# A change to a kernel

A Trainium2 kernel in Tile. Each change is traced through the code before it is run; then its result is given, and at the end why.

## The inputs

From the reference program:

~~~python
D_MODEL = 1024
BATCH = 1
SEQ = 512
DEPTH = 2
N_MIXERS = 3
N_A = len(range(0, DEPTH, N_MIXERS))
N_B = len(range(1, DEPTH, N_MIXERS))
N_C = len(range(2, DEPTH, N_MIXERS))
RMS_EPS = 1e-6
D_FF = 2816
HEAD_DIM = 64
ROPE_DIM = HEAD_DIM // 4
ROPE_THETA = 500000.0
ATTN_SCALE = HEAD_DIM ** -0.5
MASK_NEG = -1e30
SSM_D_INNER = 2 * D_MODEL
SSM_HEAD_DIM = 64
SSM_HEADS = SSM_D_INNER // SSM_HEAD_DIM
SSM_GROUPS = 8
SSM_STATE = 128
SSM_CONV = 4
SSM_CHUNK = 128
SSM_CONV_DIM = SSM_D_INNER + 2 * SSM_GROUPS * SSM_STATE
SSM_IN_DIM = SSM_D_INNER + SSM_CONV_DIM + SSM_HEADS
SWA_HEADS = D_MODEL // HEAD_DIM
SWA_KV_HEADS = 4
SWA_WINDOW = 128
SWA_BLOCK = 128
SWA_QKV_DIM = (SWA_HEADS + 2 * SWA_KV_HEADS) * HEAD_DIM
NSA_HEADS = D_MODEL // HEAD_DIM
NSA_KV_HEADS = 4
NSA_CMP_LEN = 32
NSA_CMP_STRIDE = 16
NSA_CMP_HIDDEN = 256
NSA_SEL_BLOCK = 64
NSA_TOP_N = 8
NSA_WINDOW = 512
NSA_Q_BLOCK = 64
kernel_name = 'hybrid_ssd_swa_nsa_macaron'
_first_inputs = setup_inputs
~~~

The reference program's inputs, by name, type and shape:

~~~text
x: float32 [1, 512, 1024]
positions: int32 [1, 512]
ln_ffn1: float32 [2, 1024]
ffn1_w_in: float32 [2, 1024, 5632]
ffn1_w_out: float32 [2, 2816, 1024]
ln_mix: float32 [2, 1024]
ln_ffn2: float32 [2, 1024]
ffn2_w_in: float32 [2, 1024, 5632]
ffn2_w_out: float32 [2, 2816, 1024]
ssm_w_in: float32 [1, 1024, 6176]
ssm_conv_w: float32 [1, 4, 4096]
ssm_conv_b: float32 [1, 4096]
ssm_dt_bias: float32 [1, 32]
ssm_a_log: float32 [1, 32]
ssm_d: float32 [1, 32]
ssm_norm_w: float32 [1, 2048]
ssm_w_out: float32 [1, 2048, 1024]
swa_w_qkv: float32 [1, 1024, 1536]
swa_b_qkv: float32 [1, 1536]
swa_sinks: float32 [1, 16]
swa_w_o: float32 [1, 1024, 1024]
swa_b_o: float32 [1, 1024]
nsa_w_in: float32 [0, 1024, 2608]
nsa_pe_k: float32 [0, 32, 64]
nsa_k_w1: float32 [0, 2048, 256]
nsa_k_w2: float32 [0, 256, 64]
nsa_pe_v: float32 [0, 32, 64]
nsa_v_w1: float32 [0, 2048, 256]
nsa_v_w2: float32 [0, 256, 64]
nsa_w_o: float32 [0, 1024, 1024]
final_norm: float32 [1024]
~~~

## The kernel

This version passes the check below. Parts that the changes do not touch are left out, as marked.

~~~python
from contextlib import ExitStack
import numpy as np
import concourse.bacc as bacc
import concourse.bass as bass
import concourse.tile as tile
from concourse import mybir
from concourse._compat import with_exitstack
from concourse.bass_utils import run_bass_kernel_spmd
F32 = mybir.dt.float32
F32R = mybir.dt.float32r
I32 = mybir.dt.int32
AF = mybir.ActivationFunctionType
ALU = mybir.AluOpType
D = 1024
S = 512
KT = D // 128
DFF = 2816
FT = DFF // 128
EPS = 1e-6
# ... lines 20 to 26 stand in the diff
P_LN = 0
P_CW = P_LN + 56
P_CB = P_CW + 128
P_NW = P_CB + 32
P_BQ = P_NW + 16
P_BO = P_BQ + 12
P_DTB = P_BO + 8
P_AL = P_DTB + 32
P_D = P_AL + 32
# ... lines 36 to 50 stand in the diff
    plan = []
    def cols_over_k(w, ks, cols):
        plan.append((w, [rows(k) for k in ks], cols))
# ... lines 54 to 59 stand in the diff
            for ks in (range(0, 8), range(8, 16), range(16, 22)):
                cols_over_k(wo, ks, rows(m))
    def mamba():
        wi, wo = ("ssm_w_in", 0), ("ssm_w_out", 0)
# ... lines 64 to 90 stand in the diff
    mamba()
    ffn(2, 0)
    ffn(1, 1)
    swa()
    ffn(2, 1)
# ... lines 96 to 102 stand in the diff
    wpool = ctx.enter_context(tc.tile_pool(name="w", bufs=3))
    mpool = ctx.enter_context(tc.tile_pool(name="m", bufs=1))
    psum = ctx.enter_context(tc.tile_pool(name="ps", bufs=1, space=bass.MemoryType.PSUM))
    dram = ctx.enter_context(tc.tile_pool(name="scr", bufs=1, space=bass.MemoryType.DRAM))
    def m4(shape, dt=F32, name="m"):
        return mpool.tile(shape, dt, name=name, tag="m4", bufs=22)
    def t2(shape, dt=F32, name="t"):
        return mpool.tile(shape, dt, name=name, tag="t2", bufs=7)
    def sm(shape, dt=F32, name="s", bufs=3):
        return mpool.tile(shape, dt, name=name, tag="sm_" + name, bufs=bufs)
    def mm(shape, name="mm"):
        return psum.tile(shape, F32, name=name, tag="mm", bufs=4)
    def big(shape, name="big"):
        return psum.tile(shape, F32, name=name, tag="big", bufs=2)
    state = {"load": 0, "split": 0, "off": 0}
    raws, split = {}, {}
    def load_w():
        i = state["load"]
# ... lines 121 to 128 stand in the diff
        i = state["split"]
        if i >= len(WIDTHS):
            return
# ... lines 132 to 163 stand in the diff
    mask = cst[:, C_MASK:C_MASK + 256]
    one = cst[:, C_ONE:C_ONE + 1]
    def pcol(i):
        return par[:, i:i + 1]
    x = [None] * KT
    norm = {}
    def make_x(k, n):
        w = pcol(P_LN + n * 8 + k)
        if k == 0:
            norm["ss"] = sm([128, S], name="ss", bufs=1)
        if n < 6:
            xt = cpool.tile([128, 2, S], F32R, name=f"x{k}", tag=f"x{k}", bufs=1)
            act.activation(xt[:, 0, :], h[k], AF.Copy, scale=w)
            dve.scalar_tensor_tensor(xt[:, 1, :], h[k], w, xt[:, 0, :].bitcast(F32),
                                     op0=ALU.mult, op1=ALU.subtract)
        else:
            xt = cpool.tile([128, S], F32, name=f"y{k}", tag=f"x{k}", bufs=1)
            act.activation(xt, h[k], AF.Copy, scale=w)
        x[k] = xt
        ss = norm["ss"]
        if k == 0:
            act.activation(ss, h[k], AF.Square)
        else:
# ... lines 187 to 196 stand in the diff
        for _ in range(3):
# ... lines 198 to 219 stand in the diff
        pe.matmul(ps, wlo, xt[:, 0, :], start=False, stop=last)
    def project(eng=None):
        hi, lo = next_w(eng)
        ps = mm([128, S])
        for k in range(KT):
            sl = slice(k * 128, (k + 1) * 128)
# ... lines 226 to 236 stand in the diff
            dve.tensor_mul(t, pu, t)
            g = m4([128, 2, S], F32R, name="g")
            act.copy(g[:, 0, :], t)
# ... lines 240 to 260 stand in the diff
                mm3(ps, ws[j][0][:, sl], ws[j][1][:, sl], pair[j], j == 0, j == 1)
            if last and bias is not None:
                dve.scalar_tensor_tensor(h[m], ps, pcol(bias + m), h[m], op0=ALU.add, op1=ALU.add)
            else:
                dve.tensor_add(h[m], ps, h[m])
# ... lines 266 to 272 stand in the diff
            return [mm([128, n], name="psz") for _ in range(4)]
        dtt = sm(rowp, name="dtt", bufs=1)
        dtds = sm(rowp, name="dtds", bufs=1)
        acs = sm(rowp, name="acs", bufs=1)
        ee = sm(rowp, name="ee", bufs=1)
        cd = sm(rowp, name="cd", bufs=1)
        actr = dram.tile([128, 128], F32, name="actr")
        def z_evac(pz):
            zs = m4([128, 4, 256], name="zs")
            for c in range(4):
# ... lines 283 to 291 stand in the diff
            dve.scalar_tensor_tensor(tb, ta, -1.0, ta, op0=ALU.mult, op1=ALU.min)
            act.activation(tb, tb, AF.Exp)
            ea = sm([128, 32], name="ea", bufs=1)
            act.activation(ea, par[:, P_AL:P_AL + 32], AF.Exp)
            dve.tensor_scalar(tc_, tb, 2.0, None, op0=ALU.add)
            dve.reciprocal(tc_, tc_)
            dve.tensor_mul(tb, tb, tc_)
            dve.tensor_mul(tc_, tb, tb)
            dve.tensor_scalar(dtt, tc_, 1.0 / 15.0, None, op0=ALU.mult)
            for n in (13, 11, 9, 7, 5, 3):
                dve.scalar_tensor_tensor(dtt, dtt, 1.0 / n, tc_, op0=ALU.add, op1=ALU.mult)
            dve.scalar_tensor_tensor(dtt, dtt, 1.0, tb, op0=ALU.add, op1=ALU.mult)
            dve.tensor_scalar(ta, ta, 0.0, None, op0=ALU.max)
# ... lines 305 to 316 stand in the diff
            dve.tensor_sub(tb.rearrange(flat), pt[:, 1, 0:128], acs.rearrange(flat))
            act.activation(ee, acs, AF.Exp)
            act.activation(cd.rearrange(flat), pt[:, 1, 0:128], AF.Exp)
            act.activation(tb, tb, AF.Exp)
            dve.tensor_mul(dtds, dtt, tb)
        def conv(ps, t, out):
            xp = t2([128, S + 3], name="xp")
            pool.memset(xp[:, 0:3], 0.0)
            dve.tensor_mul(xp[:, 3:], ps, rbc)
            acc = t2([128, S], name="acc")
            act.activation(acc, xp[:, 0:S], AF.Copy, scale=pcol(P_CW + t * 4))
            for j in range(1, 4):
                dve.scalar_tensor_tensor(acc, xp[:, j:j + S], pcol(P_CW + t * 4 + j), acc,
                                         op0=ALU.mult, op1=ALU.add)
            act.activation(out, acc, AF.Silu, bias=pcol(P_CB + t))
        def per_head(v, g, c0=0, c1=4):
# ... lines 333 to 339 stand in the diff
                for c in range(2):
                    r0 = (2 * u + c) * HEADS + g * 4
                    nc.sync.dma_start(a[:, c].rearrange("p r l -> p (r l)"),
# ... lines 343 to 348 stand in the diff
                sl = slice(c * 128, (c + 1) * 128)
                pe.matmul(pc[:, c, :], bc[:, 0, sl], bc[:, 1, sl], start=True, stop=True)
            dve.tensor_mul(cb[:, 0:4, :], pc, tri.unsqueeze(1).to_broadcast([128, 4, 128]))
            pb = mm([128, 4, 128], name="psbt")
# ... lines 353 to 380 stand in the diff
                pe.matmul(pst, cb[:, 4 + c, :], xds[:, c, :], start=True, stop=True)
                if c == 0:
                    act.copy(st[:, 0, :], pst)
# ... lines 384 to 398 stand in the diff
            sg = sm([128, 4], name="sg")
            for c in range(4):
                act.activation(xtok[:, c, :], y[:, c, :], AF.Square, accum_out=sg[:, c:c + 1])
# ... lines 402 to 411 stand in the diff
                    pe.transpose(pt[:, c * 128:(c + 1) * 128], y[:, c, j * 128:(j + 1) * 128], ident)
                yt = m4([128, 2, S], F32R, name="yt")
                w = pcol(P_NW + 2 * g + j)
# ... lines 415 to 462 stand in the diff
        ang = t2([128, S], name="ang")
        dve.tensor_copy(ang, pi32)
        dve.tensor_scalar(ang, ang, cst[:, C_INVF:C_INVF + 1], None, op0=ALU.mult)
        big_ = 12582912.0
        pieces = [6.25, 17.0 / 512.0]
        rest = 2 * np.pi - sum(pieces)
        p3 = round(rest * 2 ** 22) / 2 ** 22
        pieces += [p3, float(np.float32(rest - p3))]
        for mult in (4096.0, 1.0):
            n = t2([128, S], name="n")
            dve.tensor_scalar(n, ang, float(1.0 / (2 * np.pi * mult)), None, op0=ALU.mult)
            dve.tensor_scalar(n, n, big_, None, op0=ALU.add)
            dve.tensor_scalar(n, n, big_, None, op0=ALU.subtract)
            for p in pieces:
                dve.scalar_tensor_tensor(ang, n, -p * mult, ang, op0=ALU.mult, op1=ALU.add)
        pi = 3.1415925
        dve.tensor_scalar(ang, ang, pi, -pi, op0=ALU.min, op1=ALU.max)
        sn = sm([128, S], name="sn", bufs=1)
        cs = sm([128, S], name="cs", bufs=1)
        act.activation(sn, ang, AF.Sin)
        act.activation(cs, ang, AF.Sin, scale=0.5)
        act.activation(cs, cs, AF.Square)
        dve.tensor_scalar(cs, cs, -2.0, 1.0, op0=ALU.mult, op1=ALU.add)
# ... lines 486 to 497 stand in the diff
            return t
        def rope(t):
            s = t2([128, S], name="sh")
# ... lines 501 to 507 stand in the diff
            mx = sm([128, 2, 4], name="mx")
            nm = sm([128, 2, 4], name="nm")
# ... lines 510 to 521 stand in the diff
                    pe.matmul(pss[:, i, o:], q[hs, i * 128:(i + 1) * 128], kT[kv][hs, k0:(i + 1) * 128],
                              start=True, stop=True)
                for i in range(4):
                    o = 128 if i == 0 else 0
                    dve.tensor_tensor_reduce(lg[:, i, o:], pss[:, i, o:], mask[:, o:], scale=0.125,
                                             scalar=-3.0e38, op0=ALU.add, op1=ALU.max,
                                             accum_out=mx[:, a, i:i + 1])
                dve.tensor_scalar(nm[:, a, :], mx[:, a, :], sink, -1.0, op0=ALU.max, op1=ALU.mult)
                act.activation(es[:, a, :], nm[:, a, :], AF.Exp, bias=sink)
                for i in range(4):
                    o = 128 if i == 0 else 0
                    act.activation(lg[:, i, o:], lg[:, i, o:], AF.Exp, bias=nm[:, a, i:i + 1],
# ... lines 534 to 550 stand in the diff
            yt = m4([128, 2, S], F32R, name="ot")
# ... lines 552 to 574 stand in the diff
    mamba(2)
    ffn(3)
    cs, sn = rope_tables()
# ... lines 578 to 587 stand in the diff
    c[:, C_ID:C_ID + 128] = np.eye(128)
    c[:, C_TRI:C_TRI + 128] = i[:, None] <= i[None, :]
    c[127, C_SEL:C_SEL + 128] = 1.0
    kk = np.arange(256)
    ok = (kk[None, :] > i[:, None]) & (kk[None, :] <= i[:, None] + 128)
    c[:, C_MASK:C_MASK + 256] = np.where(ok, 0.0, -1e30)
    inv = np.float32(500000.0) ** (-np.arange(0, 16, 2, dtype=np.float32) / np.float32(16))
    for base in (0, 64):
        c[base:base + 16, C_INVF] = np.concatenate([inv, inv])
# ... lines 597 to 600 left out
def kernel(x, positions, ln_ffn1, ffn1_w_in, ffn1_w_out, ln_mix, ln_ffn2, ffn2_w_in, ffn2_w_out,
# ... lines 602 to 606 left out
    off = 0
    for (name, layer), rws, cols in weight_plan():
        w = a[name][layer]
        if len(cols) == cols[-1] - cols[0] + 1 and np.all(np.diff(cols) == 1):
            part = np.stack([w[r][:, cols[0]:cols[-1] + 1] for r in rws], 1)
        else:
            part = np.stack([w[r][:, cols] for r in rws], 1)
        flat[off:off + part.size] = part.ravel()
        off += part.size
    def as_cols(v):
        return v.reshape(-1, 128).T
    def as_rows(v):
        return np.broadcast_to(v[None, :], (128, v.shape[0]))
    ln = [a["ln_ffn1"][0], a["ln_mix"][0], a["ln_ffn2"][0], a["ln_ffn1"][1], a["ln_mix"][1], a["ln_ffn2"][1],
# ... lines 621 to 627 stand in the diff
                                    as_cols(a["swa_b_o"][0]), as_rows(a["ssm_dt_bias"][0]),
                                    as_rows(a["ssm_a_log"][0]), as_rows(a["ssm_d"][0]), as_rows(sk)], axis=1))
    assert params.shape == (128, NPAR) and params.dtype == np.float32
    arrays = {
        "xT": np.ascontiguousarray(a["x"][0].T),
        "pos": np.ascontiguousarray(np.broadcast_to(a["positions"][0][None, :], (128, S))),
        "wflat": flat,
        "params": params,
        "consts": shape_consts(),
    }
# ... lines 638 to 645 stand in the diff
~~~

## The check

Each version is built for the chip and then run in the instruction-level simulator with its race detector on. The run must end, and the outputs must be finite and agree with the reference within bounds. A version can fail by a data race, a semaphore race, a deadlock, NaN or inf, wrong values, a read of memory that it has not written, or a refusal by the build. The simulator fills memory that was never written with NaN and refuses most reads of bytes that still belong to an earlier tile. Tile gives a tile its slot at its first write; tiles of one tag take their slots in the order in which the code first writes them, while other ready work may be reordered; a deadlock over slots is found when the kernel is built.

## Change 1, to the kernel above

~~~diff
--- before.py
+++ after.py
@@ -20,7 +20,6 @@
 NG = 8
 HEADS = 32
 CHUNKS = S // 128
-LAG = 2
 C_ID, C_TRI, C_SEL, C_MASK = 0, 128, 256, 384
 C_INVF, C_SGN, C_ONE = 640, 641, 642
 NCONST = 643
@@ -36,15 +35,32 @@
 P_SK = P_D + 32
 NPAR = P_SK + 16
 QHEADS = [(t, t + 4) if t < 4 else (t + 4, t + 8) for t in range(8)]
-SWA_ORDER = ["k0", "v0", "q0", "q1", "A0", "q2", "A1", "q3", "A2", "k1", "v1", "A3", "q4", "O0", "q5", "A4",
-             "q6", "A5", "q7", "O1", "A6", "A7", "O2", "O3"]
+def mamba_order():
+    o = ["z0", "d0", "B0", "e0", "C0", "X0", "h0", "Y0", "a0"]
+    for g in range(NG - 1):
+        n = g + 1
+        q = [f"O{g - 2}:{i}" for i in range(4)] if g >= 2 else [None] * 4
+        o += [f"z{n}", f"b{g}", f"B{n}", f"c{g}", q[0], q[1], f"C{n}", f"f{g}", f"h{n}", q[2], q[3], f"X{n}",
+              f"Y{n}", f"a{n}", f"g{g}"]
+    e = NG - 1
+    o += [f"O{e - 2}:0", f"O{e - 2}:1", f"b{e}", f"O{e - 2}:2", f"c{e}", f"O{e - 2}:3", f"f{e}",
+          f"O{e - 1}:0", f"O{e - 1}:1", f"O{e - 1}:2", f"O{e - 1}:3", f"g{e}",
+          f"O{e}:0", f"O{e}:1", f"O{e}:2", f"O{e}:3"]
+    return [t for t in o if t]
+MAMBA_ORDER = mamba_order()
+SWA_ORDER = """K0 V0 Q0 v0 Q1 a0 Q2 b0 a1 Q3 b1 c0 a2 K1 b2 c1 d0 a3 V1 b3 c2 d1 Q4 c3 d2 v1 O0:0 O0:1 Q5 d3 a4 Q6 b4 a5
+O0:2 O0:3 Q7 b5 c4 a6 O1:0 O1:1 b6 c5 d4 a7 O1:2 O1:3 b7 c6 d5 O2:0 O2:1 c7 d6 O2:2 O2:3 d7 O3:0 O3:1 O3:2 O3:3
+""".split()
+def parse(tok):
+    n, _, q = tok[1:].partition(":")
+    return tok[0], int(n), int(q or 0)
 def rows(k):
     return np.arange(k * 128, (k + 1) * 128)
 def qkv_cols(name):
     t = int(name[1:])
-    if name[0] == "q":
+    if name[0] == "Q":
         return np.concatenate([np.arange(64) + h * 64 for h in QHEADS[t]])
-    return np.arange(128) + 1024 + (256 if name[0] == "v" else 0) + t * 128
+    return np.arange(128) + 1024 + (256 if name[0] == "V" else 0) + t * 128
 def o_rows(t):
     return np.concatenate([np.arange(64) + h * 64 for h in QHEADS[t]])
 def weight_plan():
@@ -54,6 +70,10 @@
     def ffn(which, layer):
         wi, wo = (f"ffn{which}_w_in", layer), (f"ffn{which}_w_out", layer)
         for i in range(FT):
+            if (which, layer, i) == (1, 0, 0):
+                for k in range(0, KT, 2):
+                    cols_over_k(wi, (k, k + 1), np.concatenate([rows(0), DFF + rows(0)]))
+                continue
             cols_over_k(wi, range(KT), rows(i))
             cols_over_k(wi, range(KT), DFF + rows(i))
         for m in range(KT):
@@ -64,27 +84,27 @@
         def out(g):
             for j in range(2):
                 plan.append((wo, [rows(2 * g + j)], np.arange(D)))
-        for g in range(NG):
+        for tok in MAMBA_ORDER:
+            s, g, q = parse(tok)
             z = np.arange(256) + g * 256
-            if g == 0:
+            if tok == "z0":
                 zd = np.concatenate([z, 6144 + np.arange(32)])
                 for ks in (range(0, 3), range(3, 6), range(6, 8)):
                     cols_over_k(wi, ks, zd)
-            else:
+            elif s == "z":
                 for ks in (range(0, 4), range(4, 8)):
                     cols_over_k(wi, ks, z)
-            for c0 in (4096 + g * 128, 5120 + g * 128, 2048 + g * 256, 2048 + g * 256 + 128):
+            elif s in "BCXY":
+                c0 = {"B": 4096 + g * 128, "C": 5120 + g * 128, "X": 2048 + g * 256, "Y": 2176 + g * 256}[s]
                 cols_over_k(wi, range(KT), c0 + np.arange(128))
-            if g >= LAG:
-                out(g - LAG)
-        for g in range(NG - LAG, NG):
-            out(g)
+            elif s == "O" and q == 0:
+                out(g)
     def swa():
-        for s in SWA_ORDER:
-            if s[0] in "kvq":
-                cols_over_k(("swa_w_qkv", 0), range(KT), qkv_cols(s))
-            elif s[0] == "O":
-                u = int(s[1:])
+        for tok in SWA_ORDER:
+            s, u, q = parse(tok)
+            if s in "KVQ":
+                cols_over_k(("swa_w_qkv", 0), range(KT), qkv_cols(tok))
+            elif s == "O" and q == 0:
                 for t in (2 * u, 2 * u + 1):
                     plan.append((("swa_w_o", 0), [o_rows(t)], np.arange(D)))
     ffn(1, 0)
@@ -96,7 +116,7 @@
     return plan
 WIDTHS = [len(r) * len(c) for _, r, c in weight_plan()]
 @with_exitstack
-def trunk(ctx: ExitStack, tc: tile.TileContext, xT, pos, wflat, params, consts, outT):
+def trunk(ctx: ExitStack, tc: tile.TileContext, xT, pos, wflat, params, consts, out):
     nc = tc.nc
     act, dve, pool, pe = nc.scalar, nc.vector, nc.gpsimd, nc.tensor
     cpool = ctx.enter_context(tc.tile_pool(name="const", bufs=1))
@@ -121,8 +141,8 @@
         if i >= len(WIDTHS):
             return
         w, off = WIDTHS[i], state["off"]
-        r = wpool.tile([128, 1024], F32, name="wraw", tag="wraw", bufs=3)
-        nc.sync.dma_start(r[:, :w], wflat[off:off + 128 * w].rearrange("(p w) -> p w", w=w))
+        r = wpool.tile([128, 1024], F32R, name="wlo", tag="wlo", bufs=6)
+        nc.sync.dma_start(r[:, :w].bitcast(F32), wflat[off:off + 128 * w].rearrange("(p w) -> p w", w=w))
         raws[i] = r
         state["load"], state["off"] = i + 1, off + 128 * w
     def split_w(eng=None):
@@ -132,32 +152,38 @@
         while state["load"] <= i:
             load_w()
         w, r = WIDTHS[i], raws.pop(i)
-        hi = wpool.tile([128, 1024], F32R, name="whi", tag="whi", bufs=3)
-        lo = wpool.tile([128, 1024], F32R, name="wlo", tag="wlo", bufs=3)
-        act.copy(hi[:, :w], r[:, :w])
-        (eng or dve).tensor_sub(lo[:, :w], r[:, :w], hi[:, :w].bitcast(F32))
-        split[i] = (hi, lo)
+        hi = wpool.tile([128, 1024], F32R, name="whi", tag="whi", bufs=4)
+        if i < KT // 2:
+            dve.tensor_copy(hi[:, :w], r[:, :w].bitcast(F32))
+        else:
+            act.copy(hi[:, :w], r[:, :w].bitcast(F32))
+        (eng or dve).tensor_sub(r[:, :w], r[:, :w].bitcast(F32), hi[:, :w].bitcast(F32))
+        split[i] = (hi, r)
         state["split"] = i + 1
     used = [0]
     def next_w(eng=None):
         i = used[0]
         used[0] = i + 1
-        while state["split"] <= min(i + 1, len(WIDTHS) - 1):
+        while state["split"] <= min(i + 2, len(WIDTHS) - 1):
             split_w(eng)
-        while state["load"] <= min(i + 3, len(WIDTHS) - 1):
+        while state["load"] <= min(i + 4, len(WIDTHS) - 1):
             load_w()
         return split.pop(i)
     h = [cpool.tile([128, S], F32, name=f"h{k}") for k in range(KT)]
     cst = cpool.tile([128, NCONST], F32, name="cst")
     par = cpool.tile([128, NPAR], F32, name="par")
-    nc.scalar.dma_start(par, params)
+    nc.scalar.dma_start(par[:, 0:KT], params[:, 0:KT])
     for k in range(KT):
         nc.sync.dma_start(h[k], xT[k * 128:(k + 1) * 128, :])
-        if k == 0:
+        if k % 2 == 0:
             load_w()
-        if k == 1:
-            load_w()
-    nc.scalar.dma_start(cst, consts)
+    nc.sync.dma_start(cst, consts)
+    nc.sync.dma_start(par[:, KT:], params[:, KT:])
+    ones = cpool.tile([128, 128], F32R, name="ones")
+    pool.memset(ones.bitcast(F32), 1.0 / D)
+    warm = cpool.tile([128, 1], F32, name="warm")
+    pool.memset(warm, 0.0)
+    act.activation(warm, warm, AF.Silu)
     ident = cst[:, C_ID:C_ID + 128]
     tri = cst[:, C_TRI:C_TRI + 128]
     sel = cst[:, C_SEL:C_SEL + 128]
@@ -187,10 +213,10 @@
             sq = t2([128, S], name="sq")
             act.activation(sq, h[k], AF.Square)
             pool.tensor_add(ss, ss, sq)
-    def rsqrt(y, v, n):
-        sh = sm([128, n], I32, name=f"sh{n}")
-        xh = sm([128, n], name=f"xh{n}")
-        w = sm([128, n], name=f"rw{n}")
+    def rsqrt(y, v, n, alloc):
+        sh = alloc([128, n], I32, name=f"sh{n}")
+        xh = alloc([128, n], name=f"xh{n}")
+        w = alloc([128, n], name=f"rw{n}")
         dve.tensor_scalar(sh, v.bitcast(I32), 1, None, op0=ALU.logical_shift_right)
         dve.tensor_scalar(y.bitcast(I32), sh, -1, 0x5F3759DF, op0=ALU.mult, op1=ALU.add)
         dve.tensor_scalar(xh, v, -0.5, None, op0=ALU.mult)
@@ -198,22 +224,39 @@
             dve.tensor_mul(w, xh, y)
             dve.tensor_mul(w, w, y)
             dve.scalar_tensor_tensor(y, w, 1.5, y, op0=ALU.add, op1=ALU.mult)
-    def finish_norm():
-        ss = norm["ss"]
-        ps = big([128, 4], name="psn")
-        for c in range(4):
-            pe.matmul(ps[:, c:c + 1], ss[:, c * 128:(c + 1) * 128], one, start=True, stop=True)
-        v = sm([128, 4], name="nv")
+    def token_scale(parts, c0, n):
+        ps = mm([128, n], name="psn")
+        for c in range(n):
+            for j, ss in enumerate(parts):
+                pe.matmul(ps[:, c:c + 1], ss[:, (c0 + c) * 128:(c0 + c + 1) * 128], one,
+                          start=j == 0, stop=j == len(parts) - 1)
+        v = sm([128, n], name=f"nv{n}")
         dve.tensor_scalar(v, ps, EPS, None, op0=ALU.add)
-        rcol = sm([128, 4], name="rcol", bufs=2)
-        rsqrt(rcol, v, 4)
+        rcol = sm([128, n], name=f"rcol{n}", bufs=2)
+        rsqrt(rcol, v, n, sm)
+        return rcol
+    def spread(rcol):
         pb = big([128, S], name="psb")
         for c in range(4):
             pe.matmul(pb[:, c * 128:(c + 1) * 128], rcol[:, c:c + 1].to_broadcast([128, 128]), ident,
                       start=True, stop=True)
-        rbc = sm([128, S], name="rbc", bufs=2)
+        rbc = sm([128, S], name="rbc", bufs=1)
         act.copy(rbc, pb)
-        return rcol, rbc
+        return rbc
+    def row_scale():
+        ss = norm["ss"]
+        hi = t2([128, S], F32R, name="sshi")
+        lo = t2([128, S], F32R, name="sslo")
+        act.copy(hi, ss)
+        dve.tensor_sub(lo, ss, hi.bitcast(F32))
+        ps = big([128, S], name="psv")
+        pe.matmul(ps, ones, hi, start=True, stop=False)
+        pe.matmul(ps, ones, lo, start=False, stop=True)
+        v = t2([128, S], name="nvw")
+        dve.tensor_scalar(v, ps, EPS, None, op0=ALU.add)
+        rbc = sm([128, S], name="rbc", bufs=1)
+        rsqrt(rbc, v, S, t2)
+        return rbc
     def mm3(ps, whi, wlo, xt, first, last):
         pe.matmul(ps, whi, xt[:, 0, :], start=first, stop=False)
         pe.matmul(ps, whi, xt[:, 1, :], start=False, stop=False)
@@ -226,11 +269,22 @@
             mm3(ps, hi[:, sl], lo[:, sl], x[k], k == 0, k == KT - 1)
         return ps
     def ffn(nxt):
-        _, rbc = finish_norm()
         gs = []
         for i in range(FT):
-            pg = project()
-            pu = project()
+            if i == 0 and nxt == 1:
+                pg, pu = mm([128, S]), mm([128, S])
+                for k in range(KT):
+                    if k % 2 == 0:
+                        hi, lo = next_w()
+                    for j, ps in enumerate((pg, pu)):
+                        sl = slice((2 * (k % 2) + j) * 128, (2 * (k % 2) + j + 1) * 128)
+                        mm3(ps, hi[:, sl], lo[:, sl], x[k], k == 0, k == KT - 1)
+                rbc = spread(token_scale([norm["ss"]], 0, 4))
+            else:
+                pg = project()
+                if i == 0:
+                    rbc = row_scale()
+                pu = project()
             t = t2([128, S], name="t")
             dve.tensor_mul(t, pg, rbc)
             act.activation(t, t, AF.Silu)
@@ -240,21 +294,72 @@
             dve.tensor_sub(g[:, 1, :], t, g[:, 0, :].bitcast(F32))
             gs.append(g)
         for m in range(KT):
-            ps = mm([128, S])
-            f = 0
-            for n in (8, 8, 6):
-                hi, lo = next_w()
-                for k in range(n):
-                    sl = slice(k * 128, (k + 1) * 128)
-                    mm3(ps, hi[:, sl], lo[:, sl], gs[f], f == 0, f == FT - 1)
-                    f += 1
-            t = t2([128, S], name="t")
-            dve.scalar_tensor_tensor(t, ps, 0.5, rbc, op0=ALU.mult, op1=ALU.mult)
-            dve.tensor_add(h[m], h[m], t)
-            make_x(m, nxt)
-    def out_proj(pair, last, nxt, bias):
-        ws = [next_w(), next_w()]
-        for m in range(KT):
+            if nxt < 6 or m < KT - 1:
+                ps = mm([128, S])
+                f = 0
+                for n in (8, 8, 6):
+                    hi, lo = next_w()
+                    for k in range(n):
+                        sl = slice(k * 128, (k + 1) * 128)
+                        mm3(ps, hi[:, sl], lo[:, sl], gs[f], f == 0, f == FT - 1)
+                        f += 1
+                t = t2([128, S], name="t")
+                dve.scalar_tensor_tensor(t, ps, 0.5, rbc, op0=ALU.mult, op1=ALU.mult)
+                dve.tensor_add(h[m], h[m], t)
+                make_x(m, nxt)
+            else:
+                finish(m, [next_w() for _ in range(3)], gs, rbc)
+    def finish(m, ws, gs, rbc):
+        w = pcol(P_LN + 48 + m)
+        y = cpool.tile([128, S], F32, name=f"y{m}", tag=f"x{m}", bufs=1)
+        sq = t2([128, S], name="sq")
+        x[m] = y
+        half = S // 2
+        scales = []
+        for a in range(2):
+            ts = slice(a * half, (a + 1) * half)
+            ps = mm([128, half])
+            for f in range(FT):
+                hi, lo = ws[f // 8]
+                sl = slice(f % 8 * 128, (f % 8 + 1) * 128)
+                mm3(ps, hi[:, sl], lo[:, sl], gs[f][:, :, ts], f == 0, f == FT - 1)
+            t = t2([128, half], name="t")
+            dve.scalar_tensor_tensor(t, ps, 0.5, rbc[:, ts], op0=ALU.mult, op1=ALU.mult)
+            dve.tensor_add(h[m][:, ts], h[m][:, ts], t)
+            act.activation(sq[:, ts], h[m][:, ts], AF.Square)
+            act.activation(y[:, ts], h[m][:, ts], AF.Copy, scale=w)
+            if a == 1:
+                tr = [big([128, 2, 512], name="pso"), big([128, 2, 512], name="pso"),
+                      [mm([128, 512], name="pso2") for _ in range(2)], None]
+                for c in range(2):
+                    for k in range(KT):
+                        pe.transpose(tr[c][:, k // 4, k % 4 * 128:(k % 4 + 1) * 128],
+                                     x[k][:, c * 128:(c + 1) * 128], ident)
+            scales.append(token_scale([norm["ss"], sq], 2 * a, 2))
+        for c in range(CHUNKS):
+            r = scales[c // 2][:, c % 2:c % 2 + 1]
+            o = m4([128, 2, 512], name="out")
+            if c == 2:
+                for k in range(KT):
+                    pe.transpose(tr[2][k // 4][:, k % 4 * 128:(k % 4 + 1) * 128],
+                                 x[k][:, c * 128:(c + 1) * 128], ident)
+                act.activation(o[:, 0, :], tr[2][0], AF.Copy, scale=r)
+                dve.tensor_scalar(o[:, 1, :], tr[2][1], r, None, op0=ALU.mult)
+            else:
+                if c == 3:
+                    tr[3] = big([128, 2, 512], name="pso")
+                    for k in range(KT):
+                        pe.transpose(tr[3][:, k // 4, k % 4 * 128:(k % 4 + 1) * 128],
+                                     x[k][:, c * 128:(c + 1) * 128], ident)
+                act.activation(o[:, 0, :], tr[c][:, 0, :], AF.Copy, scale=r)
+                dve.tensor_scalar(o[:, 1, :], tr[c][:, 1, :], r, None, op0=ALU.mult)
+            nc.sync.dma_start(out[c * 128:(c + 1) * 128, :], o.rearrange("p a b -> p (a b)"))
+    out_w = {}
+    def out_proj(part, n, pair, last, nxt, bias):
+        if part == 0:
+            out_w[n] = [next_w(), next_w()]
+        ws = out_w[n]
+        for m in range(2 * part, 2 * part + 2):
             ps = mm([128, S])
             sl = slice(m * 128, (m + 1) * 128)
             for j in range(2):
@@ -266,7 +371,7 @@
             if last:
                 make_x(m, nxt)
     def mamba(nxt):
-        rcol, rbc = finish_norm()
+        rcol, rbc = None, None
         rowp = [128, CHUNKS, HEADS]
         flat = "p c h -> p (c h)"
         def z_tiles(n):
@@ -283,9 +388,9 @@
                 act.activation(zs[:, c, :], pz[c][:, 0:256], AF.Silu, scale=rcol[:, c:c + 1])
             return zs
         def steps(pz):
-            ta = sm(rowp, name="ta", bufs=1)
-            tb = sm(rowp, name="tb", bufs=1)
-            tc_ = sm(rowp, name="tc", bufs=1)
+            ta = t2(rowp, name="ta")
+            tb = t2(rowp, name="tb")
+            tc_ = t2(rowp, name="tc")
             for c in range(4):
                 dve.scalar_tensor_tensor(ta[:, c, :], pz[c][:, 256:288], rcol[:, c:c + 1],
                                          par[:, P_DTB:P_DTB + 32], op0=ALU.mult, op1=ALU.add)
@@ -305,12 +410,14 @@
             dve.scalar_tensor_tensor(dtt, dtt, 2.0, ta, op0=ALU.mult, op1=ALU.add)
             dve.scalar_tensor_tensor(ta, dtt, -1.0, ea.unsqueeze(1).to_broadcast(rowp),
                                      op0=ALU.mult, op1=ALU.mult)
+            return ta, tb
+        def steps_end(ta, tb):
             pa = big([128, 128], name="psa")
             pe.matmul(pa, tri, ta.rearrange(flat), start=True, stop=True)
             dve.tensor_copy(acs.rearrange(flat), pa)
             pt = big([128, 2, 512], name="pst")
             pe.transpose(pt[:, 0, 0:128], acs.rearrange(flat), ident)
-            at = sm([128, 128], name="at", bufs=1)
+            at = t2([128, 128], name="at")
             act.copy(at, pt[:, 0, 0:128])
             nc.sync.dma_start(actr, at)
             pe.matmul(pt[:, 1, 0:128], sel, acs.rearrange(flat), start=True, stop=True)
@@ -333,7 +440,7 @@
             return v[:, c0:c1, g * 4:(g + 1) * 4].unsqueeze(3).to_broadcast([128, c1 - c0, 4, 64])
         def heads(v):
             return v.rearrange("p c (r d) -> p c r d", r=4)
-        def ssd(g, bc, xc, zs):
+        def decay(g):
             ab = []
             for u in range(2):
                 a = m4([128, 2, 4, 128], name="abc")
@@ -343,6 +450,15 @@
                                       actr[r0:r0 + 4, :].rearrange("r l -> (r l)").unsqueeze(0)
                                       .to_broadcast([128, 512]))
                 ab.append(a)
+            for u in range(2):
+                for c in range(2):
+                    for r in range(4):
+                        i = g * 4 + r
+                        dve.tensor_scalar(ab[u][:, c, r, :], ab[u][:, c, r, :],
+                                          acs[:, 2 * u + c, i:i + 1], 0.0, op0=ALU.subtract, op1=ALU.min)
+                act.activation(ab[u], ab[u], AF.Exp)
+            return ab
+        def ssd(g, ab, bc, xc, zs, pairs):
             cb = m4([128, 8, 128], name="cb")
             pc = mm([128, 4, 128], name="psc")
             for c in range(4):
@@ -353,28 +469,24 @@
             for c in range(3):
                 pe.transpose(pb[:, c, :], bc[:, 0, c * 128:(c + 1) * 128], ident)
             act.copy(cb[:, 4:7, :], pb[:, 0:3, :])
+            yield
             px = big([128, 4, 256], name="psx")
             for c in range(4):
                 for j in range(2):
                     pe.transpose(px[:, c, j * 128:(j + 1) * 128], xc[:, j, c * 128:(c + 1) * 128], ident)
             xtok = m4([128, 4, 256], name="xtok")
             act.copy(xtok, px)
+            xds = m4([128, 4, 256], name="xds")
+            dve.tensor_mul(heads(xds[:, 0:3]), heads(xtok[:, 0:3]), per_head(dtds, g, 0, 3))
             xd = m4([128, 4, 256], name="xd")
             pool.tensor_mul(heads(xd), heads(xtok), per_head(dtt, g))
-            xds = m4([128, 4, 256], name="xds")
-            dve.tensor_mul(heads(xds[:, 0:3]), heads(xtok[:, 0:3]), per_head(dtds, g, 0, 3))
             y = m4([128, 4, 256], name="y")
             pool.tensor_mul(heads(y), heads(xtok), par[:, P_D + g * 4:P_D + g * 4 + 4].unsqueeze(1)
                             .unsqueeze(3).to_broadcast([128, 4, 4, 64]))
             for u in range(2):
-                for c in range(2):
-                    for r in range(4):
-                        i = g * 4 + r
-                        dve.tensor_scalar(ab[u][:, c, r, :], ab[u][:, c, r, :],
-                                          acs[:, 2 * u + c, i:i + 1], 0.0, op0=ALU.subtract, op1=ALU.min)
-                act.activation(ab[u], ab[u], AF.Exp)
                 dve.tensor_mul(ab[u], ab[u], cb[:, 2 * u:2 * u + 2, :].unsqueeze(2)
                                .to_broadcast([128, 2, 4, 128]))
+            yield
             st = m4([128, 3, 256], name="st")
             for c in range(3):
                 pst = mm([128, 256], name="psst")
@@ -384,15 +496,16 @@
                 else:
                     dve.tensor_mul(heads(st[:, c:c + 1, :]), heads(st[:, c - 1:c, :]), per_head(cd, g, c, c + 1))
                     dve.tensor_add(st[:, c, :], pst, st[:, c, :])
+            yield
             py = big([128, 4, 256], name="psy")
             for c in range(4):
                 for r in range(4):
                     sl = slice(r * 64, (r + 1) * 64)
                     pe.matmul(py[:, c, sl], ab[c // 2][:, c % 2, r, :], xd[:, c, sl], start=True, stop=True)
-            dve.tensor_add(y, py, y)
             po = big([128, 4, 256], name="pso")
             for c in range(1, 4):
                 pe.matmul(po[:, c, :], bc[:, 1, c * 128:(c + 1) * 128], st[:, c - 1, :], start=True, stop=True)
+            dve.tensor_add(y, py, y)
             dve.tensor_mul(heads(xds[:, 1:4]), heads(po[:, 1:4]), per_head(ee, g, 1, 4))
             dve.tensor_add(y[:, 1:4], y[:, 1:4], xds[:, 1:4])
             dve.tensor_mul(y, y, zs)
@@ -402,10 +515,10 @@
             v = sm([128, 4], name="gv")
             dve.tensor_scalar(v, sg, 1.0 / 256.0, EPS, op0=ALU.mult, op1=ALU.add)
             rn = sm([128, 4], name="rn")
-            rsqrt(rn, v, 4)
+            rsqrt(rn, v, 4, sm)
             for c in range(4):
                 dve.tensor_scalar(y[:, c, :], y[:, c, :], rn[:, c:c + 1], None, op0=ALU.mult)
-            pair = []
+            yield
             for j in range(2):
                 pt = mm([128, S], name="psyt")
                 for c in range(4):
@@ -415,48 +528,71 @@
                 act.activation(yt[:, 0, :], pt, AF.Copy, scale=w)
                 dve.scalar_tensor_tensor(yt[:, 1, :], pt, w, yt[:, 0, :].bitcast(F32),
                                          op0=ALU.mult, op1=ALU.subtract)
-                pair.append(yt)
-            return pair
-        pairs = []
-        for g in range(NG):
-            if g == 0:
-                pz = z_tiles(288)
-                for k0, n in ((0, 3), (3, 3), (6, 2)):
-                    hi, lo = next_w()
-                    for kk in range(n):
-                        k = k0 + kk
-                        sl = slice(kk * 288, (kk + 1) * 288)
-                        for c in range(4):
-                            ts = slice(c * 128, (c + 1) * 128)
-                            pe.matmul(pz[c], x[k][:, 0, ts], hi[:, sl], start=k == 0, stop=False)
-                            pe.matmul(pz[c], x[k][:, 0, ts], lo[:, sl], start=False, stop=False)
-                            pe.matmul(pz[c], x[k][:, 1, ts], hi[:, sl], start=False, stop=k == KT - 1)
-                zs = z_evac(pz)
-                steps(pz)
-            else:
-                pz = z_tiles(256)
-                for k0 in (0, 4):
-                    hi, lo = next_w(pool)
+                pairs.append(yt)
+            yield
+        def z_first():
+            nonlocal rcol, rbc
+            pz = z_tiles(288)
+            for k0, n in ((0, 3), (3, 3), (6, 2)):
+                if k0 == 6:
+                    rcol = token_scale([norm["ss"]], 0, 4)
+                    rbc = spread(rcol)
+                hi, lo = next_w()
+                for kk in range(n):
+                    k = k0 + kk
+                    sl = slice(kk * 288, (kk + 1) * 288)
                     for c in range(4):
                         ts = slice(c * 128, (c + 1) * 128)
-                        for kk in range(4):
-                            k = k0 + kk
-                            sl = slice(kk * 256, (kk + 1) * 256)
-                            pe.matmul(pz[c], x[k][:, 0, ts], hi[:, sl], start=k == 0, stop=False)
-                            pe.matmul(pz[c], x[k][:, 0, ts], lo[:, sl], start=False, stop=False)
-                            pe.matmul(pz[c], x[k][:, 1, ts], hi[:, sl], start=False, stop=k == KT - 1)
-                zs = z_evac(pz)
-            bc = m4([128, 2, S], name="bc")
-            xc = m4([128, 2, S], name="xc")
-            conv(project(), 16 + g, bc[:, 0, :])
-            conv(project(pool), 24 + g, bc[:, 1, :])
-            conv(project(), 2 * g, xc[:, 0, :])
-            conv(project(pool), 2 * g + 1, xc[:, 1, :])
-            pairs.append(ssd(g, bc, xc, zs))
-            if g >= LAG:
-                out_proj(pairs[g - LAG], False, None, None)
-        for g in range(NG - LAG, NG):
-            out_proj(pairs[g], g == NG - 1, nxt, None)
+                        pe.matmul(pz[c], x[k][:, 0, ts], hi[:, sl], start=k == 0, stop=False)
+                        pe.matmul(pz[c], x[k][:, 0, ts], lo[:, sl], start=False, stop=False)
+                        pe.matmul(pz[c], x[k][:, 1, ts], hi[:, sl], start=False, stop=k == KT - 1)
+            return pz
+        def z_next():
+            ws = [next_w(pool), next_w(pool)]
+            zs = m4([128, 4, 256], name="zs")
+            for c in range(4):
+                pz = mm([128, 256], name="psz")
+                ts = slice(c * 128, (c + 1) * 128)
+                for k in range(KT):
+                    hi, lo = ws[k // 4]
+                    sl = slice(k % 4 * 256, (k % 4 + 1) * 256)
+                    pe.matmul(pz, x[k][:, 0, ts], hi[:, sl], start=k == 0, stop=False)
+                    pe.matmul(pz, x[k][:, 0, ts], lo[:, sl], start=False, stop=False)
+                    pe.matmul(pz, x[k][:, 1, ts], hi[:, sl], start=False, stop=k == KT - 1)
+                act.activation(zs[:, c, :], pz, AF.Silu, scale=rcol[:, c:c + 1])
+            return zs
+        abs_, zss, bcs, xcs, pairs, chains = {}, {}, {}, {}, {}, {}
+        for tok in MAMBA_ORDER:
+            s, g, q = parse(tok)
+            if tok == "z0":
+                pz = z_first()
+                zss[0] = z_evac(pz)
+            elif s == "z":
+                zss[g] = z_next()
+            elif s == "d":
+                tatb = steps(pz)
+            elif s == "e":
+                steps_end(*tatb)
+            elif s == "B":
+                bcs[g] = m4([128, 2, S], name="bc")
+                conv(project(), 16 + g, bcs[g][:, 0, :])
+            elif s == "C":
+                conv(project(pool), 24 + g, bcs[g][:, 1, :])
+            elif s == "h":
+                abs_[g] = decay(g)
+            elif s == "X":
+                xcs[g] = m4([128, 2, S], name="xc")
+                conv(project(), 2 * g, xcs[g][:, 0, :])
+            elif s == "Y":
+                conv(project(pool), 2 * g + 1, xcs[g][:, 1, :])
+            elif s == "a":
+                pairs[g] = []
+                chains[g] = ssd(g, abs_.pop(g), bcs.pop(g), xcs.pop(g), zss.pop(g), pairs[g])
+                next(chains[g])
+            elif s in "bcfg":
+                next(chains[g])
+            elif s == "O":
+                out_proj(q, g, pairs[g], g == NG - 1, nxt, None)
     def rope_tables():
         pi32 = t2([128, S], I32, name="pi")
         nc.sync.dma_start(pi32, pos)
@@ -486,12 +622,15 @@
         dve.tensor_scalar(sn, sn, cst[:, C_SGN:C_SGN + 1], None, op0=ALU.mult)
         return cs, sn
     def swa(nxt, cs, sn):
-        _, rbc = finish_norm()
+        rbc = None
         swap = list(range(8, 16)) + list(range(8)) + list(range(16, 32))
         kT, vtok, pairs = [None, None], [None, None], [[] for _ in range(4)]
         qT = {}
         def evac(b):
+            nonlocal rbc
             ps = project()
+            if rbc is None:
+                rbc = row_scale()
             t = m4([128, S], name="qkv")
             dve.tensor_mul(t, ps, rbc)
             act.activation(t, t, AF.Identity, bias=pcol(P_BQ + b))
@@ -501,7 +640,7 @@
             dve.stream_shuffle(s, t, swap)
             dve.tensor_mul(s, s, sn)
             pool.tensor_mul(t, t, cs)
-            pool.tensor_add(t, t, s)
+            dve.tensor_add(t, t, s)
             return t
         def attend(t):
             kv, q = t // 4, qT.pop(t)
@@ -510,12 +649,13 @@
             es = sm([128, 2, 4], name="es")
             den = sm([128, 2, 4], name="den")
             rinv = sm([128, 4, 2], name="rinv")
-            po = mm([128, 4, 2, 64], name="pav")
+            lgs = []
             for a in range(2):
                 hs = slice(64 * a, 64 * a + 64)
                 sink = pcol(P_SK + 2 * t + a)
                 pss = big([128, 4, 256], name="pss")
                 lg = m4([128, 4, 256], name="lg")
+                lgs.append(lg)
                 for i in range(4):
                     k0 = max(i - 1, 0) * 128
                     o = 128 if i == 0 else 0
@@ -534,17 +674,28 @@
                                    accum_out=den[:, a, i:i + 1])
                 dve.tensor_add(den[:, a, :], den[:, a, :], es[:, a, :])
                 dve.reciprocal(rinv[:, :, a], den[:, a, :])
+            yield
+            pTs = []
+            for a in range(2):
                 pp = big([128, 8, 128], name="pp")
                 for b in range(1, 8):
-                    pe.transpose(pp[:, b, :], lg[:, b // 2, (b % 2) * 128:(b % 2 + 1) * 128], ident)
+                    pe.transpose(pp[:, b, :], lgs[a][:, b // 2, (b % 2) * 128:(b % 2 + 1) * 128], ident)
                 pT = m4([128, 8, 128], name="pT")
                 act.copy(pT[:, 1:8, :], pp[:, 1:8, :])
+                pTs.append(pT)
+            yield
+            po = mm([128, 4, 2, 64], name="pav")
+            for a in range(2):
+                hs = slice(64 * a, 64 * a + 64)
                 for i in range(4):
                     if i:
-                        pe.matmul(po[:, i, a, :], pT[:, 2 * i, :], vtok[kv][:, i - 1, hs], start=True, stop=False)
-                    pe.matmul(po[:, i, a, :], pT[:, 2 * i + 1, :], vtok[kv][:, i, hs], start=i == 0, stop=True)
+                        pe.matmul(po[:, i, a, :], pTs[a][:, 2 * i, :], vtok[kv][:, i - 1, hs],
+                                  start=True, stop=False)
+                    pe.matmul(po[:, i, a, :], pTs[a][:, 2 * i + 1, :], vtok[kv][:, i, hs],
+                              start=i == 0, stop=True)
             o = t2([128, 4, 2, 64], name="o")
             dve.tensor_mul(o, po, rinv.unsqueeze(3).to_broadcast([128, 4, 2, 64]))
+            yield
             pt = mm([128, S], name="pot")
             for i in range(4):
                 pe.transpose(pt[:, i * 128:(i + 1) * 128], o[:, i].rearrange("p a d -> p (a d)"), ident)
@@ -552,23 +703,29 @@
             act.copy(yt[:, 0, :], pt)
             dve.tensor_sub(yt[:, 1, :], pt, yt[:, 0, :].bitcast(F32))
             pairs[t // 2].append(yt)
-        for s in SWA_ORDER:
-            n = int(s[1:])
-            if s[0] == "q":
+            yield
+        chains = {}
+        for tok in SWA_ORDER:
+            s, n, part = parse(tok)
+            if s == "Q":
                 qT[n] = rope(evac(n))
-            elif s[0] == "k":
+            elif s == "K":
                 kT[n] = rope(evac(8 + n))
-            elif s[0] == "v":
-                vt = evac(10 + n)
+            elif s == "V":
+                vT = evac(10 + n)
+            elif s == "v":
                 pv = mm([128, 4, 128], name="pv")
                 for c in range(4):
-                    pe.transpose(pv[:, c, :], vt[:, c * 128:(c + 1) * 128], ident)
+                    pe.transpose(pv[:, c, :], vT[:, c * 128:(c + 1) * 128], ident)
                 vtok[n] = m4([128, 4, 128], name="vtok")
                 act.copy(vtok[n], pv)
-            elif s[0] == "A":
-                attend(n)
+            elif s == "a":
+                chains[n] = attend(n)
+                next(chains[n])
+            elif s in "bcd":
+                next(chains[n])
             else:
-                out_proj(pairs[n], n == 3, nxt, P_BO)
+                out_proj(part, n, pairs[n], n == 3, nxt, P_BO)
     for k in range(KT):
         make_x(k, 0)
     ffn(1)
@@ -578,10 +735,6 @@
     ffn(4)
     swa(5, cs, sn)
     ffn(6)
-    _, rbc = finish_norm()
-    for k in range(KT):
-        (pool if k % 3 == 2 else dve).tensor_mul(x[k], x[k], rbc)
-        nc.sync.dma_start(outT[k * 128:(k + 1) * 128, :], x[k])
 def shape_consts():
     c = np.zeros((128, NCONST), np.float32)
     i = np.arange(128)
@@ -621,7 +774,7 @@
           a["final_norm"]]
     cw = a["ssm_conv_w"][0].reshape(4, 32, 128).transpose(2, 1, 0).reshape(128, 128)
     bq = np.stack([a["swa_b_qkv"][0][qkv_cols(n)] for n in
-                   [f"q{t}" for t in range(8)] + ["k0", "k1", "v0", "v1"]], 1)
+                   [f"Q{t}" for t in range(8)] + ["K0", "K1", "V0", "V1"]], 1)
     sk = a["swa_sinks"][0][np.array(QHEADS).reshape(-1)]
     params = np.ascontiguousarray(np.concatenate(
         [as_cols(v) for v in ln] + [cw, as_cols(a["ssm_conv_b"][0]), as_cols(a["ssm_norm_w"][0]), bq,
@@ -638,8 +791,8 @@
     nc = bacc.Bacc("TRN2", target_bir_lowering=False, num_devices=1)
     aps = [nc.dram_tensor(n, v.shape, mybir.dt.from_np(v.dtype), kind="ExternalInput").ap()
            for n, v in arrays.items()]
-    out = nc.dram_tensor("outT", (D, S), F32, kind="ExternalOutput").ap()
+    out = nc.dram_tensor("out", (S, D), F32, kind="ExternalOutput").ap()
     with tile.TileContext(nc) as tc:
         trunk(tc, *aps, out)
     r = run_bass_kernel_spmd(nc, [arrays], core_ids=[0])
-    return np.ascontiguousarray(r.results[0]["outT"].T)[None]
+    return r.results[0]["out"][None]
~~~

### Trace

**Step 1. Inventory.**
- `LAG` goes; `MAMBA_ORDER`, a new `SWA_ORDER` and `parse` drive both weight plan and execution.
- `weight_plan`: four blocks of two k-rows × 256 columns for the first up/gate pair; token-driven mamba and swa plans.
- `load_w`/`split_w`: raw data lands in tag `wlo` (F32R, 6 bufs), the subtraction is in place, `whi` has 4 bufs, the lookahead grows.
- Start-up: `par` arrives in two DMAs, plus `ones` and `warm`.
- `finish_norm` becomes `token_scale` (tag `mm`), `spread` (tag `big`) and `row_scale` (tag `big`).
- `ffn`: interleaved first pair, `row_scale` between projections, `finish` for the last block.
- `out_proj` in four parts.
- `mamba`: `steps` split, `ta/tb/tc/at` moved to tag `t2`, `decay`, `ssd` as a generator, `z_first`, `z_next`.
- `swa`: `attend` as a generator, a lazy `rbc`.
- Output is now `(S, D)`, stored inside `finish`.

**Step 2. Plan against consumption, first blocks.** The four special blocks are each 2 × 256 = 512 wide. In `ffn(1)`, `next_w` runs at k = 0, 2, 4, 6, four times. Slice `(2*(k%2)+j)*128` gives 0, 128 for even k and 256, 384 for odd k, which matches `np.stack([...],1)` with gate columns first. The counts agree. After that, i = 1 takes two 1024-wide blocks as planned.

**Step 3. Order of mamba weights.** Both sides iterate `MAMBA_ORDER`: z0 takes three blocks, each later z two, B/C/X/Y one, and O with q == 0 two. `out(g)` appends two rows and `out_proj` part 0 takes two. `row_scale` takes none. The sequences agree.

**Step 4. Weight buffers.** `r[:, :w].bitcast(F32)` receives the DMA, `hi` is copied from it, and `tensor_sub(r, r, hi)` then overwrites the same elements with the remainder. Identical input and output addresses do not give the partial overlap that the Trainium skill's VectorE page warns of. Does `hi` finish reading raw before the subtraction overwrites it? The subtraction reads `hi`, so Tile's dependency orders it.

**Step 5. SBUF total, which is near the limit.** `h` 16384, `cst` about 2592, `par` (NPAR 364) about 1472, `x` 32768, `whi` 16384, `wlo` 24576, `m4` 22 × 4096 = 90112, `t2` 7 × 2080 = 14560, `ss` and `rbc` 4096, five row tiles 2560, `ea` 128, `sn` and `cs` 4096, `ones` 512, `warm` 32. The sum is 210272. The small tags (`nv`, `rcol`, `sh/xh/rw`, `sg`, `gv`, `rn`, `mx`, `nm`, `es`, `den`, `rinv`) add roughly 1.7 KB, giving about 211.9 KB against about 212,800. It fits narrowly.

**Step 6. PSUM in the first ffn.** `mm` has 4 one-bank slots and `big` 2 two-bank slots: 8 banks. For i = 0, `pg` and `pu` hold two `mm` slots, and `psn` from `token_scale` takes a third. `psn` is released after `dve.tensor_scalar(v, ps, EPS, ...)`. Nothing there waits on `pg`. Progress is possible.

**Step 7. PSUM in `z_first`.** `z_tiles` is
`return [mm([128, n], name="psz") for _ in range(4)]`
with n = 288: 1152 bytes, one bank, tag `mm`, four tiles. At k0 = 0, k = 0 all four are first written by `pe.matmul(pz[c], ..., start=k == 0, stop=False)`. Slots 0 to 3 are therefore held by pz[0..3].

At k0 = 3 the same tiles accumulate. At k0 = 6 the code runs
`rcol = token_scale([norm["ss"]], 0, 4)`
before the last accumulations. Its first line is `ps = mm([128, n], name="psn")`, also tag `mm`, `bufs=4`. Its first write is a matmul into a fifth `mm` tile.

Question: can one of the four slots be free at that write? A release needs all accessors of a pz tile. Those still to come are the k = 6 and 7 matmuls, then in `z_evac`
`act.activation(zs[:, c, :], pz[c][:, 0:256], AF.Silu, scale=rcol[:, c:c + 1])`
and then `steps`, which reads `pz[c][:, 256:288]` with `rcol[:, c:c+1]`. Every one of those final readers takes `rcol`.

`rcol` is written by `rsqrt(rcol, v, n, sm)`, `v` is read from `psn`, and `psn` is written only after it gets a slot. The ring is: psn slot → release of some pz → `z_evac` and `steps` readers → `rcol` → `v` → psn.

**Step 8. Can scheduling freedom break the ring?** Same-tag tiles are first written in code order, so psn is fifth among these and pz[0..3] come first. Moving the k = 6, 7 matmuls ahead of psn does not help, because the pz readers still need `rcol`. Could psn take a slot before the pz tiles? The first-write order forbids it. Could earlier `mm` tiles leave a spare? There are four slots and four live pz. The old `finish_norm` used `big([128, 4], name="psn")` and ran before `z_tiles`; both protections are gone. The `rcol` initial `None` is replaced through `nonlocal`, so no other source of the scale exists.

**Step 9. Remaining places, briefly.** `spread` uses `big`, with no `big` tile live there. In `z_next` one `pz` at a time is evacuated with the existing `rcol`, so that path is sound. In `finish`, `tr[2]` takes two `mm` tiles first written at c == 2, after both `token_scale` results; `tr[3]` waits for `tr[0]`, read at c == 0. That closes. `out_proj` holds two `whi` while C's block and the next are split: four in all. The fifth copy waits only on the O parts that follow, and those use weights already split. `mask` and `ident` come from `cst`, loaded before use through Tile's dependencies; `ffn(1)` reads `pcol` 0 to 7 from the first `par` DMA. `ss` is fp32 and `ones` holds 1/1024, exact in any reduced form.

**Step 10. Weighing.** Space fits, plan and consumption agree, and no race appears because Tile places the waits. The one certain fault is the slot ring in `z_first`: five `mm` tiles needed at once, four slots, and each release depending on the fifth. It exists on every schedule and would be met while the kernel is built, before any value is computed. The forecast is a deadlock over PSUM slots.

Verdict before the run: it deadlocks (chance of passing: 3 in 100).

### Result

The version deadlocked.

~~~text
DeadlockException: Deadlock detected!
Tile psn_2489 (needed by I-2490, InstMatmult from kernel.py::231) is waiting for a slot of tag 'mm' of pool 'ps' (bufs=4); all of that tag's slots are held by psz_2403, psz_2404, psz_2405, psz_2406.
Tile whi_2673 (needed by I-2674, InstTensorCopy from kernel.py::159) is waiting for a slot of tag 'whi' (without tag= or offset=, a tile's tag is its name) of pool 'w' (bufs=4); all of that tag's slots are held by whi_2448, whi_2519, whi_2580, whi_2633.
Tile wlo_2676 (needed by I-2677, InstDMACopy from kernel.py::145) is waiting for a slot of tag 'wlo' (without tag= or offset=, a tile's tag is its name) of pool 'w' (bufs=6); all of that tag's slots are held by wlo_2368, wlo_2410, wlo_2451, wlo_2522, wlo_2583, wlo_2636.
If the tiles on a line above must be live at the same time, raise bufs= for their tag or give some of them another tag.
  line 795, in kernel: with tile.TileContext(nc) as tc:
~~~

## Trying a fix

Step 7 found this fault: psn_2489 is the fifth tile of tag mm, and psz_2403 to psz_2406 hold its four slots until readers scaled by rcol. The whi and wlo lines follow from it. The psn of z_first needs a slot outside mm, and big is idle there.

~~~diff
--- before.py
+++ after.py
@@ -225,6 +225,6 @@
             dve.tensor_mul(w, w, y)
             dve.scalar_tensor_tensor(y, w, 1.5, y, op0=ALU.add, op1=ALU.mult)
-    def token_scale(parts, c0, n):
-        ps = mm([128, n], name="psn")
+    def token_scale(parts, c0, n, alloc=mm):
+        ps = alloc([128, n], name="psn")
         for c in range(n):
             for j, ss in enumerate(parts):
@@ -536,5 +536,5 @@
             for k0, n in ((0, 3), (3, 3), (6, 2)):
                 if k0 == 6:
-                    rcol = token_scale([norm["ss"]], 0, 4)
+                    rcol = token_scale([norm["ss"]], 0, 4, big)
                     rbc = spread(rcol)
                 hi, lo = next_w()
~~~

In z_first, psn and then psb take the two big slots, and neither waits for a psz, so rcol is computed and the four psz tiles drain. The calls in ffn and finish keep mm, the one in finish because finish fills big with its transposes. No pool grows. What remains is a fault that the deadlock hid, such as a value error in the reordered chains. Chance of passing: 83 in 100.

The patched version was refused by the build.

~~~text
DOES NOT COMPILE: [INTERNAL_ERROR] [NCC_INLA001] Unhandled exception with message: === BIR verification failed ===
Reason: Instruction output is consumed by FP32r matmult I-165 but is not rounded to FP32r
Instruction: I-82
Opcode: DMACopy
Instruction Source: (DMACopy: I-82)Source Kernel "kernel:"File "kernel.py",line 145
Output index: 0
Argument AP:
Access Pattern: [[1024,128],[1,512]]
Offset: 0
Memory Location: {wlo_81}@SB<0,70272>(128x4096)#Internal DebugInfo: <wlo_81||[128, 1024]>
[cut]
~~~

### A second try, on top of the first

The deadlock is gone, and a fault that it hid now shows. DMACopy I-82 at line 145 writes 512 columns of wlo_81, a tile that FP32r matmult I-165 reads. The change gave raw data and remainder one F32R tile: `load_w` fills `r` through `bitcast(F32)`, and `split_w` subtracts in place. The later rounded write does not excuse the DMA, because the verifier judges that output too. Raw data needs an F32 tile of its own, as before the change. With `wraw` 2, `wlo` 4 and `whi` 4, the ten buffers of 4096 bytes stay ten. `ones` too is filled in F32, by a memset, and feeds the matmuls of `row_scale`. The patch gives it an F32 source and a rounding copy, and an `m4` slot lends the source its space. The message is cut after its `Memory Location` line.

~~~diff
--- before.py
+++ after.py
@@ -142,6 +142,6 @@
             return
         w, off = WIDTHS[i], state["off"]
-        r = wpool.tile([128, 1024], F32R, name="wlo", tag="wlo", bufs=6)
-        nc.sync.dma_start(r[:, :w].bitcast(F32), wflat[off:off + 128 * w].rearrange("(p w) -> p w", w=w))
+        r = wpool.tile([128, 1024], F32, name="wraw", tag="wraw", bufs=2)
+        nc.sync.dma_start(r[:, :w], wflat[off:off + 128 * w].rearrange("(p w) -> p w", w=w))
         raws[i] = r
         state["load"], state["off"] = i + 1, off + 128 * w
@@ -154,10 +154,11 @@
         w, r = WIDTHS[i], raws.pop(i)
         hi = wpool.tile([128, 1024], F32R, name="whi", tag="whi", bufs=4)
+        lo = wpool.tile([128, 1024], F32R, name="wlo", tag="wlo", bufs=4)
         if i < KT // 2:
-            dve.tensor_copy(hi[:, :w], r[:, :w].bitcast(F32))
+            dve.tensor_copy(hi[:, :w], r[:, :w])
         else:
-            act.copy(hi[:, :w], r[:, :w].bitcast(F32))
-        (eng or dve).tensor_sub(r[:, :w], r[:, :w].bitcast(F32), hi[:, :w].bitcast(F32))
-        split[i] = (hi, r)
+            act.copy(hi[:, :w], r[:, :w])
+        (eng or dve).tensor_sub(lo[:, :w], r[:, :w], hi[:, :w].bitcast(F32))
+        split[i] = (hi, lo)
         state["split"] = i + 1
     used = [0]
@@ -181,5 +182,7 @@
     nc.sync.dma_start(par[:, KT:], params[:, KT:])
     ones = cpool.tile([128, 128], F32R, name="ones")
-    pool.memset(ones.bitcast(F32), 1.0 / D)
+    onef = m4([128, 128], name="onef")
+    pool.memset(onef, 1.0 / D)
+    dve.tensor_copy(ones, onef)
     warm = cpool.tile([128, 1], F32, name="warm")
     pool.memset(warm, 0.0)
~~~

Every printed writer of wlo, whi and ones now gives F32R output, so the FP32r rule should hold. The space total is unchanged. A wlo tile lives as long as its whi partner, and both tags have four slots, so the split that waits during a parted O block waits as it did before. The raw tiles leave at each split. The risks left are a wait over two raw slots and a value or race fault in the new order. Chance of passing: 82 in 100.

The patched version passed the check.

The run confirms both repairs together: it ended, and its outputs agreed with the reference, though the patched version was not run on a chip. For the check, the patch cures both faults. It gives up the in-place remainder, and with two `wraw` slots the third and fourth start-up loads wait for splits. The `ones` hunk is not proven: the message named only wlo_81.

## Why change 1 failed

Two rules decide the first fault, both stated with the check: a tile takes its slot at its first write, and tiles of one tag are first written in code order. Before the change `finish_norm` took `psn` from `big` and ran before `z_tiles`, so computing `rcol` never needed an `mm` slot that a `psz` tile could hold.

The deadlock hid a second fault, a refusal by the verifier. Its rule stands in the second run's message, here for a DMACopy from the kernel input `wflat`: its output, which an FP32r matmult consumes, must be rounded to FP32r. A DMA through `bitcast(F32)` puts plain F32 data there. That the subtraction later writes the same elements in F32R does not satisfy the build.

Before the change the DMA wrote an F32 tile `wraw`, and of the weight tiles the matmuls read only `whi` and `wlo`, which `act.copy` and `tensor_sub` wrote as F32R. The norm sums used the F32 column `one` and no F32R `ones`.

On a chip. The build stops while the instructions are being ordered, so no program exists and nothing reaches a chip.

The trace in hindsight. Steps 7 and 8 decided the first result: four live `pz`, a fifth `mm` tile, and every release depending on `rcol`.

Step 4 asked only whether the in-place subtraction is ordered, and that order holds. It did not ask whether the DMA may write a tile that FP32r matmuls read, which the second run refused. Step 10 therefore weighed only one of the two faults.

Step 9 is false twice. "`ffn(1)` reads `pcol` 0 to 7": those are read by the `make_x(k, 0)` loop before it; inside `ffn(1)`, `make_x(m, 1)` reads columns 8 to 15, from the second `par` DMA. "The fifth copy waits only on the O parts that follow": after O takes two blocks, `whi` holds two O, C and X; C's own `project(pool)` frees a slot before O parts 2 and 3.

Step 5's sum was recounted and stands. The patched version keeps it, with ten weight buffers and the F32 source of `ones` in an `m4` slot.

To carry over. When a computation that needs a PSUM tile is moved to a place where other tiles of that tag are live, count them at its first write. If they fill all the slots, check that at least one can be released without the value being computed. When raw data and its rounded form are given one tile, check every writer of that tile against what the matmul accepts.
